# A change to a kernel

A Trainium2 kernel in Tile. Each change is traced through the code before it is run; then its result is given, and at the end why.

## The inputs

From the reference program:

~~~python
D_MODEL = 1024
BATCH = 1
SEQ = 4096
DEPTH = 1
ATTN_WIDTH = D_MODEL // 2
HGRN_WIDTH = D_MODEL - ATTN_WIDTH
MIX_WIDTH = ATTN_WIDTH + HGRN_WIDTH
ATTN_HEAD_DIM = 64
ATTN_HEADS = ATTN_WIDTH // ATTN_HEAD_DIM
HGRN_EXPAND = 128
HGRN_HEADS = HGRN_WIDTH // HGRN_EXPAND
DILATED_PATTERNS = ((128, 1), (512, 4), (2048, 16))
ATTN_BLOCK = 128
ROPE_THETA = 500000.0
ROPE_DIMS = ATTN_HEAD_DIM // 4
HGRN_CHUNK = 64
NORM_EPS = 1e-6
IN_COLS = 4 * ATTN_WIDTH + 4 * HGRN_WIDTH
kernel_name = "hymba_dilated_attn_hgrn2_hybrid"
_first_inputs = setup_inputs
_narrow_inputs = setup_inputs
_drawn_inputs = setup_inputs
def setup_inputs(seed: int = 0) -> dict:
    key = jax.random.key(seed)
    ks = jax.random.split(key, 10)
    x = jax.random.normal(ks[0], (BATCH, SEQ, D_MODEL), jnp.float32)
    offset = jax.random.randint(ks[1], (BATCH, 1), 0, 4096, dtype=jnp.int32)
    positions = (offset + jnp.arange(SEQ, dtype=jnp.int32)[None, :]).astype(jnp.int32)
    w_in = jax.random.normal(ks[2], (DEPTH, D_MODEL, IN_COLS), jnp.float32) * D_MODEL ** -0.5
    w_out = jax.random.normal(ks[3], (DEPTH, MIX_WIDTH, D_MODEL), jnp.float32) * MIX_WIDTH ** -0.5
    mix_norm_w = 1.0 + 0.02 * jax.random.normal(ks[4], (DEPTH, D_MODEL), jnp.float32)
    attn_out_norm_w = 1.0 + 0.02 * jax.random.normal(ks[5], (DEPTH, ATTN_WIDTH), jnp.float32)
    hgrn_out_norm_w = 1.0 + 0.02 * jax.random.normal(ks[6], (DEPTH, HGRN_WIDTH), jnp.float32)
    hgrn_lb_raw = 0.1 * jax.random.normal(ks[7], (DEPTH + 1, HGRN_WIDTH), jnp.float32)
    final_norm_w = 1.0 + 0.02 * jax.random.normal(ks[8], (D_MODEL,), jnp.float32)
    return {"x": x, "positions": positions, "w_in": w_in, "w_out": w_out,
            "mix_norm_w": mix_norm_w, "attn_out_norm_w": attn_out_norm_w,
            "hgrn_out_norm_w": hgrn_out_norm_w, "hgrn_lb_raw": hgrn_lb_raw,
            "final_norm_w": final_norm_w}
def setup_inputs(seed=0):
    import zlib
    import numpy as np
    out = dict(_first_inputs(seed))
    spreads = {}
    factors = {}
    for name, (base, spread) in spreads.items():
        noise = np.random.default_rng([zlib.crc32(name.encode()), seed]).standard_normal(out[name].shape)
        drawn = base * np.exp(spread * noise) if base else spread * noise
        out[name] = __import__('jax').numpy.asarray(drawn.astype(out[name].dtype))
    for name, factor in factors.items():
        out[name] = (out[name] * factor).astype(out[name].dtype)
    return out
def setup_inputs(seed=0):
    out = dict(_narrow_inputs(seed))
    wider = {'mix_norm_w': 3.6,
     'attn_out_norm_w': 8.65,
     'hgrn_out_norm_w': 8.59,
     'hgrn_lb_raw': 12.0,
     'final_norm_w': 3.37}
    for name, times in wider.items():
        mean = out[name].mean()
        out[name] = (mean + times * (out[name] - mean)).astype(out[name].dtype)
    return out
def setup_inputs(seed=0):
    import zlib
    import numpy as np
    out = dict(_drawn_inputs(seed))
    spreads = {}
    factors = {}
    for name, (base, spread) in spreads.items():
        noise = np.random.default_rng([zlib.crc32(name.encode()), seed]).standard_normal(out[name].shape)
        drawn = base * np.exp(spread * noise) if base else spread * noise
        out[name] = __import__('jax').numpy.asarray(drawn.astype(out[name].dtype))
    for name, factor in factors.items():
        out[name] = (out[name] * factor).astype(out[name].dtype)
    return out
~~~

## The kernel

This version passes the check below.

~~~python
from contextlib import ExitStack
import numpy as np
import concourse.bacc as bacc
import concourse.bass as bass
import concourse.tile as tile
from concourse import mybir
from concourse._compat import with_exitstack
from concourse.bass_utils import run_bass_kernel_spmd
F32 = mybir.dt.float32
F32R = mybir.dt.float32r
I32 = mybir.dt.int32
U8 = mybir.dt.uint8
AF = mybir.ActivationFunctionType
ALU = mybir.AluOpType
AX = mybir.AxisListType
PSUM = bass.MemoryType.PSUM
DRAM = bass.MemoryType.DRAM
S = 4096
D = 1024
NB = 32
KT = 8
NH = 8
EPS = 1e-6
NEG = -1e30
TWO_PI = 6.283185307179586
C1 = 6.28125
C2 = float(np.float32(1.9353071795e-03))
C3 = TWO_PI - C1 - C2
MAGIC = 12582912.0
BIG = 1.0e19
ORDER = ["A0", "A1", "A2", "A3", "H0", "H1", "H2", "H3"]
def cols(t, r, d, j, n, p=slice(None)):
    return t[p].rearrange("p (g r u) -> p r g u", r=d, u=8)[:, r, 16 * j : 16 * (j + n)]
@with_exitstack
def layer(ctx: ExitStack, tc: tile.TileContext, x, xT, xP, pos, w_in, w_out, nw, anw, hnw, lbraw, fnw,
          ident_in, mask_in, trih_in, invf_in, out):
    nc = tc.nc
    V, A, G, T = nc.vector, nc.scalar, nc.gpsimd, nc.tensor
    dma = nc.sync.dma_start
    const = ctx.enter_context(tc.tile_pool(name="const", bufs=1))
    dram = ctx.enter_context(tc.tile_pool(name="scratch", bufs=1, space=DRAM))
    qk_d = [dram.tile([128, 4, S], F32, name=f"qk_d{p}") for p in range(4)]
    v_d = [dram.tile([S, 2, 128], F32, name=f"v_d{p}") for p in range(4)]
    xh_d = [dram.tile([4, 128, 1024], F32, name=f"xh_d{t}") for t in range(NB // 2)]
    sg_d = dram.tile([S, 512], F32, name="sg_d")
    y_d = dram.tile([S, D], F32, name="y_d")
    ml_d = dram.tile([NH, 2, 2, S], F32, name="ml_d")
    omlb_d = dram.tile([1, 512], F32, name="omlb_d")
    rstd_d = dram.tile([1, S], F32, name="rstd_d")
    ident = const.tile([128, 128], F32, name="ident")
    mask = const.tile([128, 3, 256], F32, name="mask")
    caus = const.tile([128, 128], U8, name="caus")
    nwt = const.tile([128, KT], F32, name="nwt")
    nnwt = const.tile([128, KT], F32, name="nnwt")
    mid = ExitStack()
    wp = mid.enter_context(tc.tile_pool(name="wp", bufs=8))
    xp = mid.enter_context(tc.tile_pool(name="xp", bufs=2))
    one = ExitStack()
    p1p = one.enter_context(tc.tile_pool(name="p1p", bufs=2))
    ssq = p1p.tile([128, NB], F32, name="ssq", bufs=1)
    rstd = p1p.tile([128, NB], F32, name="rstd", bufs=1)
    rcos = p1p.tile([128, NB, 16], F32, name="rcos", bufs=1)
    rsin = p1p.tile([128, NB, 16], F32, name="rsin", bufs=1)
    rstdn = const.tile([128, NB], F32, name="rstdn")
    dma(nwt, nw)
    V.tensor_scalar(nnwt, nwt, -1.0, None, op0=ALU.mult)
    def rotary_tables():
        su = p1p.tile([128, 2, 512], F32, name="C", bufs=3).rearrange("p g c -> p (g c)")
        ang, kk, wrap = (su[:, 256 * i : 256 * (i + 1)].rearrange("p (b e) -> p b e", e=8) for i in range(3))
        pf, inv, pt = su[:, 768 : 768 + NB], su[:, 800:808], su[:, 832 : 832 + NB].bitcast(I32)
        dma(pt, pos)
        dma(inv, invf_in)
        V.tensor_copy(pf, pt)
        V.tensor_tensor(ang, pf.unsqueeze(2).to_broadcast([128, NB, 8]), inv.unsqueeze(1).to_broadcast([128, NB, 8]),
                        op=ALU.mult)
        V.tensor_scalar(kk, ang, 1.0 / TWO_PI, MAGIC, op0=ALU.mult, op1=ALU.add)
        V.tensor_scalar(kk, kk, MAGIC, None, op0=ALU.subtract)
        for c in (C1, C2, C3):
            V.scalar_tensor_tensor(ang, kk, -c, ang, op0=ALU.mult, op1=ALU.add)
        lim = 3.1415925
        V.tensor_scalar(kk, ang, TWO_PI / 4, None, op0=ALU.add)
        V.tensor_scalar(wrap, kk, TWO_PI / 2, -TWO_PI, op0=ALU.is_gt, op1=ALU.mult)
        V.tensor_tensor(kk, kk, wrap, op=ALU.add)
        for t in (ang, kk):
            V.tensor_scalar(t, t, lim, -lim, op0=ALU.min, op1=ALU.max)
        A.activation(rsin[:, :, 8:16], ang, AF.Sin)
        V.tensor_scalar(rsin[:, :, 0:8], rsin[:, :, 8:16], -1.0, None, op0=ALU.mult)
        for n in range(2):
            A.activation(rcos[:, :, 8 * n : 8 * n + 8], kk, AF.Sin)
    def constants():
        trih = p1p.tile([128, 128], F32, name="trih", tag="gvA", bufs=1)
        for t, src in ((ident, ident_in), (mask, mask_in), (trih, trih_in)):
            dma(t, src)
        V.tensor_scalar(caus, trih, 0.0, None, op0=ALU.is_gt)
    def lower_bounds():
        lb = p1p.tile([4, 2, 128], F32, name="lb", tag="sg")
        mx = p1p.tile([4, 128], F32, name="lbm", bufs=1)
        dma(lb, lbraw.rearrange("t (h e) -> h t e", h=4))
        V.tensor_max(mx, lb[:, 0], lb[:, 1])
        for t in range(2):
            V.tensor_sub(lb[:, t], lb[:, t], mx)
        A.activation(lb, lb, AF.Exp)
        V.tensor_add(mx, lb[:, 0], lb[:, 1])
        V.reciprocal(mx, mx)
        V.tensor_mul(mx, mx, lb[:, 1])
        dma(omlb_d.rearrange("o (h e) -> (o h) e", h=4), mx)
    def rsqrt(pool, u, n, scale, eps, tag):
        m = pool.tile([128, n], F32, name=tag + "m")
        V.tensor_scalar(m, u, scale, eps, op0=ALU.mult, op1=ALU.add)
        r = pool.tile([128, n], F32, name=tag + "r")
        A.activation(r, m, AF.Ln)
        A.activation(r, r, AF.Exp, scale=-0.5)
        q = pool.tile([128, n], F32, name=tag + "q")
        V.tensor_mul(q, r, r)
        V.tensor_mul(q, q, m)
        V.tensor_scalar(q, q, -0.5, 1.5, op0=ALU.mult, op1=ALU.add)
        V.tensor_mul(r, r, q)
        return r
    def after(i, j):
        tc.add_manual_dep(i.ins, j.ins.name, mybir.DependencyInfo(mybir.DependencyClass.NoSync, mybir.DependencyReason.DATA),
                          reason="order of accumulation groups in a bank")
    def fetch_w(g, k, rp, tag, bufs):
        raw = rp.tile([128, 512], F32, name=tag, bufs=bufs)
        dma(raw, w_in[g, k])
        return raw
    def load_w(g, raws=()):
        for k in range(KT):
            raw = raws[k] if k < len(raws) else fetch_w(g, k, xp, "raw", 3)
            hi = wp.tile([128, 512], F32R, name="whi", bufs=8)
            lo = wp.tile([128, 512], F32R, name="wlo", bufs=8)
            for c, s in ((slice(0, 128), nnwt), (slice(128, 512), nwt)):
                A.activation(hi[:, c], raw[:, c], AF.Copy, scale=s[:, k : k + 1])
                V.scalar_tensor_tensor(lo[:, c], raw[:, c], s[:, k : k + 1], hi[:, c].bitcast(F32),
                                       op0=ALU.mult, op1=ALU.subtract)
            yield hi, lo
    def split_tile(src, lo_eng, pool, tag, bufs):
        t = pool.tile([128, 1024], F32R, name=tag, bufs=bufs)
        hi, lo = t[:, 0:512], t[:, 512:1024]
        A.activation(hi, src, AF.Copy)
        lo_eng.tensor_tensor(lo, src, hi.bitcast(F32), op=ALU.subtract)
        return t
    def parts(t):
        return t[:, 0:512], t[:, 512:1024]
    def project(X, W):
        ps = ps_t.tile([128, 512], F32, name="att")
        for k in range(KT):
            hi, lo = X[k // 4]
            c = slice((k % 4) * 128, (k % 4 + 1) * 128)
            whi, wlo = W[k]
            T.matmul(ps, hi[:, c], whi, start=(k == 0), stop=False)
            T.matmul(ps, hi[:, c], wlo, start=False, stop=False)
            T.matmul(ps, lo[:, c], whi, start=False, stop=(k == KT - 1))
        return ps
    def load_pair(t, g):
        res = []
        with tc.high_priority():
            for q in range(4):
                if g == 4:
                    raw = xp.tile([128, 512], F32, name="raw", bufs=3)
                    dma(raw, xP[t, :, q * 512 : (q + 1) * 512])
                    xs = split_tile(raw, G, xp, "xs", 5)
                    dma(xh_d[t][q], xs.bitcast(F32))
                else:
                    xs = xp.tile([128, 1024], F32R, name="xs", bufs=5)
                    dma(xs.bitcast(F32), xh_d[t][q])
                res.append(parts(xs))
        return res
    def accumulate(groups):
        first = None
        for k in range(KT):
            for g, (o, pairs) in enumerate(groups):
                for n, (l, r) in enumerate(pairs(k)):
                    m = T.matmul(o, l, r, start=first is None, stop=(k == KT - 1 and g == len(groups) - 1 and n == 2))
                    if first is None:
                        first = m
                    elif k == 0 and n == 0:
                        after(m, first)
    def project_T(X, W):
        ps = ps_p.tile([128, 512], F32, name="proj")
        def pairs(c):
            def f(k):
                xs = slice(k % 2 * 256, k % 2 * 256 + 256)
                (xh, xl), (wh, wl) = X[k // 2], W[k]
                return (wh[:, c], xh[:, xs]), (wh[:, c], xl[:, xs]), (wl[:, c], xh[:, xs])
            return f
        accumulate([(ps[:, 256 * n : 256 * (n + 1)], pairs(slice(128 * n, 128 * (n + 1)))) for n in range(2)])
        return ps
    def project_N(X, W):
        ps = ps_p.tile([128, 512], F32, name="proj")
        def pairs(n):
            def f(k):
                a = k % 2 * 256 + n * 128
                xs, c = slice(a, a + 128), slice(256, 512)
                (xh, xl), (wh, wl) = X[k // 2], W[k]
                return (xh[:, xs], wh[:, c]), (xh[:, xs], wl[:, c]), (xl[:, xs], wh[:, c])
            return f
        accumulate([(ps[:, 256 * n : 256 * (n + 1)], pairs(n)) for n in range(2)])
        return ps
    def row_stats(t):
        s2 = p1p.tile([128, 2, 2], F32, name="s2")
        for i in range(2):
            for h in range(2):
                xr = xp.tile([128, 512], F32, name="raw", bufs=3)
                dma(xr, x[(2 * t + i) * 128 : (2 * t + i + 1) * 128, h * 512 : (h + 1) * 512])
                A.activation(xr, xr, AF.Square, accum_out=s2[:, i, h : h + 1])
        V.tensor_add(ssq[:, 2 * t : 2 * t + 2], s2[:, :, 0], s2[:, :, 1])
        r = rsqrt(p1p, ssq[:, 2 * t : 2 * t + 2], 2, 1.0 / D, EPS, "rs")
        V.tensor_copy(rstd[:, 2 * t : 2 * t + 2], r)
    def sigm(e):
        V.tensor_scalar(e, e, BIG, 1.0, op0=ALU.min, op1=ALU.add)
        A.activation(e, e, AF.Ln)
        A.activation(e, e, AF.Exp, scale=-1.0)
    def attn_rows(P, b, C, gv):
        bs = slice(b * 128, (b + 1) * 128)
        t2 = p1p.tile([128, 2, 4, 16], F32, name="rot")
        c = C[:, :, 0:256].rearrange("p g (q e) -> p g q e", q=4)
        for n in range(2):
            sn = rsin[:, b : b + 1, 8 * n : 8 * n + 8].unsqueeze(1).to_broadcast([128, 2, 4, 8])
            V.tensor_mul(t2[:, :, :, 8 * n : 8 * n + 8], c[:, :, :, 8 - 8 * n : 16 - 8 * n], sn)
        c16 = c[:, :, :, 0:16]
        V.tensor_mul(c16, c16, rcos[:, b : b + 1, :].unsqueeze(1).to_broadcast([128, 2, 4, 16]))
        V.tensor_add(c16, c16, t2)
        hl = p1p.tile([128, 2, 2, 128], F32R, name="hl")
        rv = C[:, :, 256:384].rearrange("p g (q e) -> p g q e", q=2)
        V.tensor_copy(hl[:, :, :, 0:64], rv)
        G.tensor_tensor(hl[:, :, :, 64:128], rv, hl[:, :, :, 0:64].bitcast(F32), op=ALU.subtract)
        for g in range(2):
            dma(v_d[2 * P + g][bs], hl[:, g].bitcast(F32))
        pt_ = ps_x.tile([128, 512], F32, name="tr")
        for g in range(2):
            for q in range(2):
                T.transpose(pt_[:, g * 256 + q * 128 : g * 256 + (q + 1) * 128], C[:, g, q * 128 : (q + 1) * 128], ident)
        st = p1p.tile([128, 2, 4, 128], F32R, name="stk")
        p4 = pt_.rearrange("p (g n c) -> p g n c", g=2, n=2)
        A.activation(st[:, :, 0:2], p4, AF.Copy)
        V.tensor_sub(st[:, :, 2:4], p4, st[:, :, 0:2].bitcast(F32))
        for g in range(2):
            dma(qk_d[2 * P + g][:, :, bs], st[:, g].bitcast(F32))
        e = p1p.tile([128, 2, 128], F32, name="sg")
        A.activation(e, C[:, :, 384:512], AF.Exp, scale=-1.0)
        sigm(e)
        V.tensor_mul(e, e, C[:, :, 384:512])
        V.tensor_mul(e, e, gv)
        dma(sg_d[bs, P * 256 : (P + 1) * 256], e.rearrange("p g c -> p (g c)"))
    hst = {}
    def load_vec(pool, p):
        c = slice(p * 128, (p + 1) * 128)
        v0 = pool.tile([128, 128], F32, name="gv0H", bufs=1)
        dma(v0, hnw[:, c].partition_broadcast(128))
        v1 = pool.tile([128, 2], F32, name="gv1", bufs=2)
        dma(v1[:, 0:1], omlb_d[:, c].rearrange("o c -> c o"))
        V.tensor_scalar(v1[:, 1:2], v1[:, 0:1], -1.0, None, op0=ALU.mult)
        return v0, v1
    def hgrn_gates(t, ps):
        omlb, nomlb = hvec[1][:, 0:1], hvec[1][:, 1:2]
        rb = hp.tile([128, 256], F32, name="hrb", bufs=1)
        dma(rb, rstd_d[:, t * 256 : (t + 1) * 256].partition_broadcast(128))
        z = hp.tile([128, 2, 256], F32, name="hz", bufs=1)
        e = hp.tile([128, 2, 256], F32, name="he", bufs=1)
        V.tensor_tensor(z, ps.rearrange("p (a c) -> p a c", a=2), rb.unsqueeze(1).to_broadcast([128, 2, 256]), op=ALU.mult)
        A.activation(e, z, AF.Exp, scale=-1.0)
        sigm(e)
        G.tensor_tensor(z[:, 1], z[:, 1], e[:, 1], op=ALU.mult)
        cum = hp.tile([128, 256], F32, name="hcum", bufs=1)
        A.activation(cum, e[:, 0], AF.Ln, scale=nomlb, bias=1.0)
        V.tensor_tensor_scan(cum, keep, cum, 0.0, op0=ALU.mult, op1=ALU.add)
        c2 = cum.rearrange("p (n c) -> p n c", n=2)
        V.scalar_tensor_tensor(c2, c2[:, :, 127:128].to_broadcast([128, 2, 128]), -0.5, c2, op0=ALU.mult, op1=ALU.add)
        ea = hp.tile([128, 256], F32, name="hea", bufs=2)
        A.activation(ea, cum, AF.Exp)
        A.activation(cum, cum, AF.Exp, scale=-1.0)
        qd = hp.tile([128, 256], F32, name="hqd", bufs=2)
        G.tensor_tensor(qd, z[:, 1], ea, op=ALU.mult)
        kd = hp.tile([128, 256], F32, name="hkd", bufs=2)
        V.scalar_tensor_tensor(kd, e[:, 0], omlb, cum, op0=ALU.mult, op1=ALU.mult)
        return qd, kd, ea
    def hgrn_values(t, ps):
        n0 = 2 * t % 4
        if n0 == 0:
            hst["gv"] = hp.tile([128, 4, 256], F32, name="hgv", bufs=2)
            hst["ss"] = hp.tile([128, 4], F32, name="hss", bufs=2)
        gv = hst["gv"][:, n0 : n0 + 2]
        for n in range(2):
            b = 2 * t + n
            A.activation(gv[:, n], ps[:, 256 * n : 256 * (n + 1)], AF.Copy, scale=rstdn[:, b : b + 1])
        e = hp.tile([128, 2, 128], F32, name="heg", bufs=1)
        A.activation(e, gv[:, :, 0:128], AF.Exp, scale=-1.0)
        sigm(e)
        G.tensor_tensor(gv[:, :, 0:128], gv[:, :, 0:128], e, op=ALU.mult)
        G.tensor_tensor(gv[:, :, 0:128], gv[:, :, 0:128], hvec[0].unsqueeze(1).to_broadcast([128, 2, 128]), op=ALU.mult)
    def hgrn_block(hh, b, qd, kd, g):
        st = hst
        vo = st["gv"][:, b % 4, 128:256]
        p = ps_h.tile([128, 512], F32, name=f"hp{b % 2 + 1}")
        T.transpose(p[:, 0:128], kd, ident)
        k = hp.tile([128, 128], F32, name="hk", bufs=2)
        A.activation(k, p[:, 0:128], AF.Copy)
        T.matmul(p[0:64, 0:128], kd[:, 0:64], qd, start=True, stop=True)
        T.matmul(p[64:128, 64:128], kd[:, 64:128], qd[:, 64:128], start=True, stop=True)
        att = atts[b % 2]
        V.copy_predicated(att, caus, p[:, 0:128])
        kv = T.matmul(p[:, 128:256], k, vo, start=True, stop=True)
        po = p[:, 256:384]
        o1 = T.matmul(po, att, vo, start=True, stop=(b == 0))
        after(o1, kv)
        if b > 0:
            sp = hp.tile([128, 128], F32, name="hs", bufs=2)
            V.tensor_scalar(sp, st["R"], st["g"], g, op0=ALU.mult, op1=ALU.mult)
            T.matmul(po, qd, sp, start=False, stop=True)
        R = hp.tile([128, 128], F32, name="hR", bufs=2)
        if b > 0:
            V.tensor_add(R, p[:, 128:256], sp)
        else:
            V.tensor_copy(R, p[:, 128:256])
        st["R"], st["g"] = R, g
        A.activation(vo, po, AF.Copy)
        A.activation(p[:, 384:512], vo, AF.Square, accum_out=st["ss"][:, b % 4 : b % 4 + 1])
        if b % 4 == 3:
            r = rsqrt(hp, st["ss"], 4, 1.0 / 128, EPS, "hr")
            gv = st["gv"]
            for i in range(4):
                V.scalar_tensor_tensor(gv[:, i, 128:256], gv[:, i, 128:256], r[:, i : i + 1], gv[:, i, 0:128],
                                       op0=ALU.mult, op1=ALU.mult)
            b0 = b - 3
            yv = y_d[b0 * 128 : (b0 + 4) * 128, 512 + hh * 128 : 512 + (hh + 1) * 128].rearrange("(i r u) c -> i u r c", r=16, u=8)
            for i in range(4):
                dma(yv[i], gv[:, i, 128:256])
    def load_qk(h, c0, n):
        cs = slice(c0, c0 + n)
        qk = qk_d[h // 2][64 * (h % 2) : 64 * (h % 2) + 64]
        for t, u0, u1 in ((KH, 1, 1), (KL, 3, 3), (QS, 0, 2)):
            dma(t[0:64, cs].bitcast(F32), qk[:, u0, cs])
            dma(t[64:128, cs].bitcast(F32), qk[:, u1, cs])
    def queries(d, r, j0):
        if d == 1:
            return QS[:, 128 * j0 : 128 * (j0 + 4)]
        q = tp.tile([128, 512], F32R, name="qc", bufs=2)
        if d == 16:
            v = QS.rearrange("p (g r u) -> p r g u", r=16, u=8)[:, r : r + 2]
            G.tensor_copy(q.rearrange("p (r g u) -> p r g u", r=2, u=8), v)
        else:
            G.tensor_copy(q.rearrange("p (g u) -> p g u", u=8), cols(QS, r, d, j0, 4))
        return q
    def score(h, d, r, j0, q, ml, loc):
        ps = ps_t.tile([128, 512], F32, name="att")
        pt = tp.tile([128, 512], F32, name="pt", bufs=5)
        off = 0
        parts = []
        for j in (j0, j0 + 1):
            nk = 2 if j else 1
            o = ps[:, off : off + 128 * nk]
            ks = (r, d, j - nk + 1, nk)
            T.matmul(o, q[:, j % 2 * 128 : (j % 2 + 1) * 128], cols(KH, *ks), start=True, stop=False)
            T.matmul(o, q[:, j % 2 * 128 : (j % 2 + 1) * 128], cols(KL, *ks), start=False, stop=True)
            parts.append((j, nk, o, off))
            off += 128 * nk
        for j, nk, o, off in parts:
            if d == 1:
                m, l = ml[:, 0, j, 2:3], ml[:, 1, j, 2:3]
            else:
                c = j * d + r
                m, l = ml[:, 0, c : c + 1], ml[:, 1, c : c + 1]
            p_ = pt[:, off : off + 128 * nk]
            V.tensor_tensor_reduce(out=p_, in0=o, in1=mask[:, (1, 4, 16).index(d), 256 - 128 * nk : 256], scale=-0.125, scalar=3e38,
                                   op0=ALU.add, op1=ALU.min, accum_out=m)
            A.activation(p_, p_, AF.Exp, scale=-1.0, bias=m, accum_out=l)
            for k in range(nk):
                loc[(j - nk + 1 + k, j)] = pt[:, off + 128 * k : off + 128 * (k + 1)]
    def flip(d, j0, nb, loc):
        units = [(k, q) for k in (j0, j0 + 1) for q in (k, k + 1) if q < nb]
        w = 128 * len(units)
        ps = ps_t.tile([128, 512], F32, name="att")
        for n, u in enumerate(units):
            T.transpose(ps[:, n * 128 : (n + 1) * 128], loc[u], ident)
        ph = tp.tile([128, 512], F32R, name="ph", bufs=4)
        pl = tp.tile([128, 512], F32R, name="pl", bufs=4)
        A.activation(ph[:, :w], ps[:, :w], AF.Copy)
        V.tensor_sub(pl[:, :w], ps[:, :w], ph[:, :w].bitcast(F32))
        return {u: (ph, pl, n * 128) for n, u in enumerate(units)}
    def weigh(seq, out):
        po = ps_o.tile([128, 512], F32, name="po")
        steps = [(v, pp[:, o : o + 128 * n], c, n) for (v, (ph, pl, o), c, n) in seq for pp in (ph, pl)]
        for s, (v, rh, c, n) in enumerate(steps):
            T.matmul(po[:, 128 * c : 128 * (c + n)], v, rh, start=(s == 0), stop=(s == len(steps) - 1))
        return po
    def other(po, o, c=slice(0, 512)):
        t = tp.tile([128, 512], F32, name="pot", bufs=2)
        A.activation(t[o : o + 64, c], po[64 - o : 128 - o, c], AF.Copy)
        return t[o : o + 64, c]
    def exchange(h, di, ml, nat):
        d = (16, 4)[di]
        md = ml_d[h, di]
        ps = ps_t.tile([64, 128], F32, name="att")
        T.transpose(ps, ml.rearrange("i q c -> i (q c)"), ident)
        mt = tp.tile([64, 128], F32, name="mt", tag="mr", bufs=1)
        V.tensor_copy(mt, ps)
        for q in range(2):
            if d == 16:
                mv = md[q].rearrange("(j g r u) -> j r g u", g=16, r=d, u=8)
                for j in range(2):
                    dma(mv[j], mt[32 * q + 16 * j : 32 * q + 16 * (j + 1)].rearrange("r (g u) -> r g u", u=8))
            else:
                mv = md[q].rearrange("(j g r u) -> r j g u", g=16, r=d, u=8)
                for r in range(d):
                    dma(mv[r], mt[32 * q + r : 32 * (q + 1) : d].rearrange("j (g u) -> j g u", u=8))
        mr = tp.tile([32, 2, 128], F32, name="mr", tag="mr", bufs=1)
        dma(mr, md.rearrange("q (b i) -> b q i", i=128))
        return mr
    def arrive(di, mr, nat):
        ps = ps_t.tile([128, 2, 32], F32, name="att")
        for q in range(2):
            T.transpose(ps[:, q], mr[:, q], ident[0:32, 0:32])
        V.tensor_copy(nat[:, :, :, di], ps)
    def head(h):
        p, i = h // 2, h % 2
        nat = tp.tile([128, 2, NB, 3], F32, name="nat", bufs=2)
        pend = []
        for di, d in enumerate((16, 4, 1)):
            nb = NB // d
            sv = v_d[p].rearrange("(j g r u) q c -> r j g u q c", g=16, r=d, u=8)
            ml = nat if d == 1 else tp.tile([128, 2, NB], F32, name="ml", bufs=1)
            loc = {}
            ready = []
            for r in range(d):
                loc[r] = {}
                for j in range(0, nb, 2):
                    ready.append(("s", r, j))
            flips = [(r, j, min(j + 2, nb - 2)) for r in range(d) for j in range(0, nb, 2)]
            fl, carry, grp = {}, None, []
            vh = None
            for n in range(len(ready) + 2):
                if n < len(ready):
                    _, r, j = ready[n]
                    if n % 2 == 0:
                        qc = queries(d, r, j)
                    score(h, d, r, j, qc[:, 256 * (n % 2) : 256 * (n % 2 + 1)], ml, loc[r])
                    yield 1.0
                done = n - 2
                while flips and flips[0][0] * (nb // 2) + flips[0][2] // 2 <= done:
                    r, j, _ = flips.pop(0)
                    first = (j % 4 == 0) if d != 16 else (r % 2 == 0)
                    if first:
                        vh = tp.tile([128, 4, 128], F32R, name="vh", bufs=3)
                        if d == 16:
                            for n2 in range(4):
                                dma(vh[:, n2].bitcast(F32), sv[r + n2 // 2, n2 % 2, :, :, i, :])
                        elif d == 4:
                            for n2 in range(4):
                                dma(vh[:, n2].bitcast(F32), sv[r, j + n2, :, :, i, :])
                        else:
                            dma(vh.bitcast(F32), v_d[p][j * 128 : (j + 4) * 128, i, :].rearrange("(j p) c -> p j c", p=128))
                        fl = {}
                    f = flip(d, j, nb, loc[r])
                    fl.update({(r,) + u: x for u, x in f.items()})
                    yield 1.0
                    if first:
                        continue
                    if d == 16:
                        r0 = r - 1
                        seq = [(vh[:, 2 * n2], fl[(r0 + n2, 0, 0)], 2 * n2, 2) for n2 in range(2)]
                        seq += [(vh[:, 2 * n2 + 1], fl[(r0 + n2, 1, 1)], 2 * n2 + 1, 1) for n2 in range(2)]
                        po = weigh(seq, None)
                        pv = po.rearrange("p (r g u) -> p r g u", r=2, u=8)
                        V.tensor_tensor(OA[0:64].rearrange("p (g r u) -> p r g u", r=16, u=8)[:, r0 : r0 + 2],
                                        pv[0:64], other(po, 0).rearrange("p (r g u) -> p r g u", r=2, u=8), op=ALU.add)
                        yield 1.0
                        continue
                    j0 = j - 2
                    if j0 == 0:
                        carry = None
                    seq = [(vh[:, n2], fl[(r, j0 + n2, j0 + n2)], n2, 2) for n2 in (0, 2, 1)]
                    seq.append((vh[:, 3], fl[(r, j0 + 3, j0 + 3)], 3, 1))
                    if carry is not None:
                        seq.append(carry + (0, 1))
                    po = weigh(seq, None)
                    if j0 + 4 < nb:
                        carry = (vh[:, 3], fl[(r, j0 + 3, j0 + 4)])
                    if d == 4:
                        V.tensor_tensor(cols(OA, r, 4, j0, 4, slice(64, 128)), po[64:128].rearrange("p (g u) -> p g u", u=8),
                                        other(po, 64).rearrange("p (g u) -> p g u", u=8), op=ALU.add)
                        yield 1.0
                        continue
                    g = j0 // 4
                    if g % 2 == 0:
                        o1 = tp.tile([128, 512], F32, name="o1", bufs=2)
                    c1 = slice(256 * (g % 2), 256 * (g % 2 + 1))
                    for e, c in ((0, slice(0, 256)), (64, slice(256, 512))):
                        V.tensor_tensor(o1[e : e + 64, c1], po[e : e + 64, c], other(po, e, c), op=ALU.add)
                    if h + 1 < NH and g:
                        load_qk(h + 1, 512 * (g - 1), 512)
                        if g == 7:
                            load_qk(h + 1, 512 * g, 512)
                    yield 1.0
                    if g % 2:
                        yield from finish(h, 4 * (g - 1), o1, nat)
                if di and n == 3:
                    arrive(di - 1, pend.pop(), nat)
            if d != 1:
                pend.append(exchange(h, di, ml, nat))
    def finish(h, b0, o1, nat):
        bs = slice(b0 * 128, (b0 + 8) * 128)
        sg = tp.tile([128, 8, 64], F32, name="sgt", bufs=1)
        dma(sg, sg_d[bs, 64 * h : 64 * h + 64].rearrange("(i p) c -> p i c", p=128))
        nm, ls = nat[:, 0, b0 : b0 + 8], nat[:, 1, b0 : b0 + 8]
        top = tp.tile([128, 8], F32, name="top", bufs=1)
        V.tensor_reduce(top, nm, axis=AX.X, op=ALU.min)
        wt = tp.tile([128, 8, 3], F32, name="wt", bufs=1)
        V.tensor_sub(wt, top.unsqueeze(2).to_broadcast([128, 8, 3]), nm)
        A.activation(wt, wt, AF.Exp)
        dw = tp.tile([128, 8, 3], F32, name="dw", bufs=1)
        V.tensor_mul(dw, wt, ls)
        den = tp.tile([128, 8], F32, name="den", bufs=1)
        V.reduce_sum(den, dw, axis=AX.X)
        V.tensor_mul(den, den, den)
        pr = tp.tile([128, 8, 3, 64], F32, name="pr", bufs=1)
        for u in range(4):
            ps = ps_t.tile([128, 2, 3, 64], F32, name="att")
            b = u // 2 * 4 + u % 2
            for n in range(2):
                c = slice((b0 + b + 2 * n) * 128, (b0 + b + 2 * n + 1) * 128)
                T.transpose(ps[:, n, 0:2].rearrange("p a b -> p (a b)"), OA[:, c], ident)
            T.transpose(ps[:, :, 2], o1[:, u * 128 : (u + 1) * 128], ident)
            bs2 = slice(b, b + 3, 2)
            V.tensor_tensor(pr[:, bs2], ps, wt[:, bs2].unsqueeze(3).to_broadcast([128, 2, 3, 64]), op=ALU.mult)
            yield 1.0
        num = pr[:, :, 1]
        G.tensor_tensor(num, pr[:, :, 0], num, op=ALU.add)
        G.tensor_tensor(num, num, pr[:, :, 2], op=ALU.add)
        sq = pr[:, :, 0]
        A.activation(sq, num, AF.Square)
        ss = tp.tile([128, 8], F32, name="nss", bufs=1)
        V.reduce_sum(ss, sq, axis=AX.X)
        V.scalar_tensor_tensor(ss, den, 64 * EPS, ss, op0=ALU.mult, op1=ALU.add)
        r = rsqrt(tp, ss, 8, 1.0 / 64, 0.0, "nr")
        G.tensor_tensor(num, num, r.unsqueeze(2).to_broadcast([128, 8, 64]), op=ALU.mult)
        G.tensor_tensor(num, num, sg, op=ALU.mult)
        dma(y_d[bs, 64 * h : 64 * h + 64].rearrange("(i p) c -> p i c", p=128), num)
        yield 0.5
    HEAD_COST = 48 * 2 + 24 + 4 * 4.5
    def attention():
        for c0 in range(0, S, 1024):
            load_qk(0, c0, 1024)
            yield 0.0
        for h in range(NH):
            yield from head(h)
    def take(budget):
        while budget > 0 and queue:
            c = next(queue[0], None)
            if c is None:
                queue.pop(0)
            else:
                budget -= c
        return budget
    psq = ExitStack()
    ps_m = psq.enter_context(tc.tile_pool(name="ps_m", bufs=5, space=PSUM))
    ps_x = psq.enter_context(tc.tile_pool(name="ps_x", bufs=3, space=PSUM))
    w1 = one.enter_context(tc.tile_pool(name="w1", bufs=20))
    def plain_w(P, j):
        res = []
        for k in range(4):
            raw = fetch_w(2 * P, 4 * j + k, xp, "raw", 3)
            hi = wp.tile([128, 512], F32R, name="whi", bufs=8)
            lo = wp.tile([128, 512], F32R, name="wlo", bufs=8)
            s = nwt[:, 4 * j + k : 4 * j + k + 1]
            A.activation(hi, raw, AF.Copy, scale=s)
            V.scalar_tensor_tensor(lo, raw, s, hi.bitcast(F32), op0=ALU.mult, op1=ALU.subtract)
            res.append((hi, lo))
        return res
    def summed_w(P, W):
        W.update({n: [None] * 4 for n in ("T1", "T2", "T3", "T4", "B22")})
        for k in range(4):
            B = []
            for j in range(2):
                tag, shape, bufs, dt = ("stk", [128, 2, 4, 128], 2, F32R) if 2 * k + j in (3, 4) else ("C", [128, 2, 512], 3, F32)
                r = p1p.tile(shape, dt, name=tag, bufs=bufs)
                if dt == F32R:
                    r = r.rearrange("p n q c -> p n (q c)").bitcast(F32)
                s = nwt[:, 4 * j + k : 4 * j + k + 1]
                for n in range(2):
                    dma(r[:, n], w_in[2 * P + n, 4 * j + k])
                    A.activation(r[:, n], r[:, n], AF.Copy, scale=s)
                B += [r[:, 0], r[:, 1]]
            b11, b12, b21, b22 = B
            def unit(name, src):
                W[name][k] = parts(split_tile(src, V, w1, "tw", 20))
            unit("B22", b22)
            V.tensor_tensor(b11, b12, b11, op=ALU.subtract)
            t2 = p1p.tile([128, 512], F32, name="tmp", bufs=2)
            V.tensor_tensor(t2, b22, b11, op=ALU.subtract)
            unit("T2", t2)
            unit("T1", b11)
            V.tensor_tensor(b12, b22, b12, op=ALU.subtract)
            unit("T3", b12)
            V.tensor_tensor(b21, b21, t2, op=ALU.subtract)
            unit("T4", b21)
    def load_unit(t, then=None):
        a, X = {}, {}
        for i, j in ((0, 0), (1, 0), (1, 1), (0, 1)):
            a[i, j] = p1p.tile([128, 512], F32, name="xr", bufs=5)
            dma(a[i, j], xT[2 * t + i, :, j * 512 : (j + 1) * 512])
        def split(name, src, eng):
            X[name] = parts(split_tile(src, eng, *((p1p, "ss", 3) if name in ("S2", "S3", "S4") else (xp, "xs", 5))))
        split("A11", a[0, 0], V)
        if then:
            then()
        s1 = p1p.tile([128, 512], F32, name="tmp", bufs=2)
        G.tensor_tensor(s1, a[1, 1], a[1, 0], op=ALU.add)
        s2 = p1p.tile([128, 512], F32, name="tmp", bufs=2)
        G.tensor_tensor(s2, s1, a[0, 0], op=ALU.subtract)
        split("S2", s2, V)
        split("A12", a[0, 1], G)
        split("S1", s1, G)
        V.tensor_tensor(a[1, 0], a[0, 0], a[1, 0], op=ALU.subtract)
        split("S3", a[1, 0], G)
        G.tensor_tensor(s2, a[0, 1], s2, op=ALU.subtract)
        split("S4", s2, G)
        split("A22", a[1, 1], G)
        return X
    def half(ps, X, W, start=True):
        for k in range(4):
            c = slice(k * 128, (k + 1) * 128)
            (hi, lo), (whi, wlo) = X, W[k]
            T.matmul(ps, hi[:, c], whi, start=start and k == 0, stop=False, skip_group_check=not start)
            T.matmul(ps, hi[:, c], wlo, start=False, stop=False, skip_group_check=not start)
            T.matmul(ps, lo[:, c], whi, start=False, stop=(k == 3), skip_group_check=not start)
    def plain_products(t, X, W, C0, third=True):
        pa = ps_m.tile([128, 512], F32, name="m")
        half(pa, X["A11"], W["B11"])
        u2 = p1p.tile([128, 512], F32, name="u2", bufs=2)
        A.activation(u2, pa, AF.Copy)
        pe = None
        if third:
            pe = ps_m.tile([128, 512], F32, name="m")
            half(pe, X["S4"], W["B22"])
        half(pa, X["A12"], W["B21"], start=False)
        A.activation(C0[:, 0], pa, AF.Copy, scale=rstd[:, 2 * t : 2 * t + 1])
        return u2, pe
    def unit_rows(P, t, X, W, gv, C0, begun):
        u2, pe = begun
        b0, b1 = 2 * t, 2 * t + 1
        C1 = p1p.tile([128, 2, 512], F32, name="C", bufs=3)
        if pe is None:
            pe = ps_m.tile([128, 512], F32, name="m")
            half(pe, X["S4"], W["B22"])
        pb = ps_m.tile([128, 512], F32, name="m")
        half(pb, X["S2"], W["T2"])
        V.tensor_tensor(u2, pb, u2, op=ALU.add)
        pc = ps_m.tile([128, 512], F32, name="m")
        half(pc, X["S1"], W["T1"])
        u4 = p1p.tile([128, 512], F32, name="u4", bufs=1)
        V.tensor_tensor(u4, pc, u2, op=ALU.add)
        V.tensor_tensor(C0[:, 1], pe, u4, op=ALU.add)
        A.activation(C0[:, 1], C0[:, 1], AF.Copy, scale=rstd[:, b0 : b0 + 1])
        pd = ps_m.tile([128, 512], F32, name="m")
        half(pd, X["S3"], W["T3"])
        V.tensor_tensor(C1[:, 1], pd, u4, op=ALU.add)
        half(pd, X["A22"], W["T4"], start=False)
        V.tensor_tensor(C1[:, 0], pd, u2, op=ALU.add)
        A.activation(C1, C1, AF.Copy, scale=rstd[:, b1 : b1 + 1])
        attn_rows(P, b0, C0, gv)
        attn_rows(P, b1, C1, gv)
    def row_tile():
        return p1p.tile([128, 2, 512], F32, name="C", bufs=3)
    rotary_tables()
    W = {"B11": plain_w(0, 0)}
    def tables_done():
        tc.strict_bb_all_engine_barrier()
        A.preload_act_table_set("natural_log_exp_and_others")
    X = load_unit(0, tables_done)
    W["B21"] = plain_w(0, 1)
    summed_w(0, W)
    constants()
    for P in range(2):
        if P:
            W = {"B11": plain_w(1, 0), "B21": plain_w(1, 1)}
            summed_w(1, W)
        gv = p1p.tile([128, 2, 128], F32, name="gvA", bufs=1)
        dma(gv, anw[:, P * 256 : (P + 1) * 256].rearrange("o (g c) -> o g c", g=2).partition_broadcast(128))
        early = None
        for t in range(NB // 2):
            if not P and t != 1:
                row_stats(t)
            if early:
                C0, begun = early
                early = None
            else:
                C0 = row_tile()
                begun = plain_products(t, X, W, C0)
            Xn = load_unit((t + 1) % (NB // 2)) if (P, t) != (1, NB // 2 - 1) else None
            if (P, t) == (0, 0):
                row_stats(1)
                C0n = row_tile()
                early = C0n, plain_products(1, Xn, W, C0n, third=False)
            unit_rows(P, t, X, W, gv, C0, begun)
            X = Xn
            if (P, t) == (0, 3):
                lower_bounds()
            if (P, t) == (1, 2):
                pr_ = ps_x.tile([128, 512], F32, name="tr")
                T.transpose(pr_[0:32, 0:128], rstd, ident)
                rr = p1p.tile([32, 128], F32, name="rr", bufs=1)
                V.tensor_copy(rr.rearrange("b (u r) -> b r u", r=16), pr_[0:32, 0:128].rearrange("b (r u) -> b r u", u=8))
                T.transpose(pr_[:, 128:160], rr, ident[0:32, 0:32])
                V.tensor_copy(rstdn, pr_[:, 128:160])
                dma(rstd_d.rearrange("o (b p) -> (o b) p", p=128), rr)
    one.close()
    psq.close()
    ps_p = ctx.enter_context(tc.tile_pool(name="ps_p", bufs=1, space=PSUM))
    ps_t = ctx.enter_context(tc.tile_pool(name="ps_t", bufs=4, space=PSUM))
    ps_o = ctx.enter_context(tc.tile_pool(name="ps_o", bufs=1, space=PSUM))
    ps_h = ctx.enter_context(tc.tile_pool(name="ps_h", bufs=1, space=PSUM))
    two = ExitStack()
    big = two.enter_context(tc.tile_pool(name="big", bufs=1))
    tp = two.enter_context(tc.tile_pool(name="tp", bufs=2))
    QS = big.tile([128, S], F32R, name="QS")
    KH = big.tile([128, S], F32R, name="KH")
    KL = big.tile([128, S], F32R, name="KL")
    OA = big.tile([128, S], F32, name="OA")
    queue = [attention()]
    rate = NH * HEAD_COST / (4 * NB - 20)
    left = 0.0
    three = ExitStack()
    hp = three.enter_context(tc.tile_pool(name="hp", bufs=1))
    atts = []
    for i in range(2):
        t = hp.tile([128, 128], F32, name=f"att{i}", bufs=1)
        V.memset(t, 0.0)
        atts.append(t)
    keep = hp.tile([128, 256], F32, name="keep", bufs=1)
    V.memset(keep, 1.0)
    V.memset(keep[:, 0:256:128], 0.0)
    X = load_pair(0, 4)
    W = list(load_w(4))
    for _ in range(4):
        next(queue[0])
    for g in range(4, 8):
        hvec = load_vec(hp, g - 4)
        for t in range(NB // 2):
            qd, kd, ea = hgrn_gates(t, project_T(X, W))
            hgrn_values(t, project_N(X, W))
            if (g, t) != (7, NB // 2 - 1):
                X = load_pair((t + 1) % (NB // 2), g + (t + 1) // (NB // 2))
            for n in range(2):
                c = slice(128 * n, 128 * (n + 1))
                hgrn_block(g - 4, 2 * t + n, qd[:, c], kd[:, c], ea[:, 128 * n + 127 : 128 * n + 128])
                left = take(left + rate)
        if g < 7:
            W = list(load_w(g + 1))
    def fetch_wo(n, k, rp, tag, bufs):
        raw = rp.tile([128, 512], F32, name=tag, bufs=bufs)
        dma(raw, w_out[k * 128 : (k + 1) * 128, n * 512 : (n + 1) * 512])
        return raw
    def split_wo(raw, hi, lo):
        A.activation(hi, raw, AF.Copy)
        V.tensor_sub(lo, raw, hi.bitcast(F32))
        return hi, lo
    def load_y(b):
        res = []
        for hf in range(2):
            yt = xp.tile([128, 512], F32, name="raw", bufs=3)
            dma(yt, y_d[b * 128 : (b + 1) * 128, hf * 512 : (hf + 1) * 512])
            pt_ = ps_h.tile([128, 512], F32, name=f"hp{hf + 1}")
            for k in range(4):
                c = slice(k * 128, (k + 1) * 128)
                T.transpose(pt_[:, c], yt[:, c], ident)
            res.append(parts(split_tile(pt_, V, xp, "xs", 5)))
        return res
    WO = [[], []]
    for k in range(KT):
        raw = fetch_wo(0, k, xp, "raw", 3)
        WO[0].append(split_wo(raw, wp.tile([128, 512], F32R, name="whi", bufs=8), wp.tile([128, 512], F32R, name="wlo", bufs=8)))
    three.close()
    fp = two.enter_context(tc.tile_pool(name="fp", bufs=2))
    raws = [fetch_wo(1, k, fp, "woraw", 4) for k in range(4)]
    fnwt = fp.tile([128, D], F32, name="fnwt", bufs=1)
    dma(fnwt, fnw.partition_broadcast(128))
    take(10 ** 9)
    Y = [load_y(0), load_y(1)]
    ps0 = [project(Y[0], WO[0]), project(Y[1], WO[0])]
    w1hi = big.tile([128, S], F32R, name="w1hi", tag="QS")
    w1lo = big.tile([128, S], F32R, name="w1lo", tag="KH")
    xr4 = big.tile([128, S], F32, name="xr4", tag="KL")
    for k in range(KT):
        raw = raws[k] if k < 4 else fetch_wo(1, k, fp, "woraw", 4)
        c = slice(k * 512, (k + 1) * 512)
        WO[1].append(split_wo(raw, w1hi[:, c], w1lo[:, c]))
    xrs = {}
    def residual(b, n, ps):
        if b not in xrs:
            xrs[b] = xr4[:, b % 4 * D : (b % 4 + 1) * D]
            dma(xrs[b], x[b * 128 : (b + 1) * 128, :])
        cn = slice(n * 512, (n + 1) * 512)
        V.tensor_add(xrs[b][:, cn], ps, xrs[b][:, cn])
    def final_norm(b):
        xr = xrs.pop(b)
        ss = fp.tile([128, 2], F32, name="fss")
        for n in range(2):
            sq = fp.tile([128, 512], F32, name="fsq")
            A.activation(sq, xr[:, n * 512 : (n + 1) * 512], AF.Square, accum_out=ss[:, n : n + 1])
        V.tensor_add(ss[:, 0:1], ss[:, 0:1], ss[:, 1:2])
        r = rsqrt(fp, ss[:, 0:1], 1, 1.0 / D, EPS, "fr")
        V.scalar_tensor_tensor(xr, xr, r, fnwt, op0=ALU.mult, op1=ALU.mult)
        dma(out[b * 128 : (b + 1) * 128, :].rearrange("(u r) c -> r u c", r=16), xr)
    for b in range(2):
        residual(b, 0, ps0[b])
    for b in range(2):
        residual(b, 1, project(Y[b], WO[1]))
        final_norm(b)
    Yn = load_y(2)
    for b in range(2, NB):
        Yb, Yn = Yn, load_y(b + 1) if b + 1 < NB else None
        for n in range(2):
            residual(b, n, project(Yb, WO[n]))
        final_norm(b)
    two.close()
    mid.close()
def kernel(x, positions, w_in, w_out, mix_norm_w, attn_out_norm_w, hgrn_out_norm_w, hgrn_lb_raw, final_norm_w):
    f = np.float32
    xs = np.ascontiguousarray(x[0])
    xc = np.ascontiguousarray(xs.reshape(NB, 8, 16, D).transpose(0, 2, 1, 3)).reshape(S, D)
    xT = np.ascontiguousarray(xc.reshape(NB, 128, KT, 128).transpose(0, 3, 2, 1)).reshape(NB, 128, D)
    idx = []
    for name in ORDER:
        p = int(name[1])
        if name[0] == "A":
            for t in range(4):
                idx.append(np.arange(128) + 512 * t + 128 * p)
        else:
            for t in (1, 0, 3, 2):
                idx.append(np.arange(128) + 2048 + 512 * t + 128 * p)
    idx = np.concatenate(idx)
    w = np.ascontiguousarray(w_in[0][:, idx].reshape(KT, 128, 8, 512).transpose(2, 0, 1, 3))
    i = np.arange(128)
    ms = []
    for m in (16, 4, 1):
        n = m * (i // (8 * m) * 8 + i % 8) + i // 8 % m
        for lower in (False, True):
            ms.append(np.where((n[:, None] >= n[None, :]) if lower else (n[:, None] <= n[None, :]), 0.0, NEG).astype(f))
    arrays = {
        "x": xc,
        "xT": xT,
        "xP": np.ascontiguousarray(xs.reshape(NB // 2, 256, KT, 128).transpose(0, 3, 2, 1)).reshape(NB // 2, 128, 2 * D),
        "pos": np.ascontiguousarray(positions[0].reshape(NB, 8, 16).transpose(2, 1, 0).reshape(128, NB)),
        "w_in": w,
        "w_out": np.ascontiguousarray(w_out[0]),
        "nw": np.ascontiguousarray(mix_norm_w[0].reshape(KT, 128).T),
        "anw": np.ascontiguousarray(attn_out_norm_w[0].reshape(1, 512)),
        "hnw": np.ascontiguousarray(hgrn_out_norm_w[0].reshape(1, 512)),
        "lbraw": np.ascontiguousarray(hgrn_lb_raw),
        "fnw": np.ascontiguousarray(final_norm_w.reshape(1, D)),
        "ident_in": np.eye(128, dtype=f),
        "mask_in": np.concatenate(ms, axis=1).reshape(128, 3, 256),
        "trih_in": ((i[:, None] <= i[None, :]) - 0.5).astype(f),
        "invf_in": np.tile((f(500000.0) ** (-np.arange(8, dtype=f) * f(0.125))).astype(f), (128, 1)),
    }
    nc = bacc.Bacc("TRN2", target_bir_lowering=False, num_devices=1)
    args = [nc.dram_tensor(n, a.shape, mybir.dt.from_np(a.dtype), kind="ExternalInput").ap() for n, a in arrays.items()]
    o = nc.dram_tensor("out", (S, D), F32, kind="ExternalOutput").ap()
    with tile.TileContext(nc, schedule_with_timeline_sim=True) as tc:
        layer(tc, *args, o)
    r = run_bass_kernel_spmd(nc, [arrays], core_ids=[0])
    return r.results[0]["out"].reshape(1, S, D)
~~~

## The check

Each version is built for the chip and then run in the instruction-level simulator with its race detector on. The run must end, and the outputs must be finite and agree with the reference within bounds. A version can fail by a data race, a semaphore race, a deadlock, NaN or inf, wrong values, a read of memory that it has not written, or a refusal by the build. The simulator fills memory that was never written with NaN and refuses most reads of bytes that still belong to an earlier tile. Tile gives a tile its slot at its first write; tiles of one tag take their slots in the order in which the code first writes them, while other ready work may be reordered; a deadlock over slots is found when the kernel is built. The race detector takes semaphore waits and drains, with what follows from them, as order. Queue order serves between TensorE's matmuls and transposes, except in the row-tile case below; on another engine it does not order a compute instruction's write after an earlier compute instruction's read, whatever the distance. It also counts as data races, when nothing orders them, two engines on one PSUM bank and 32-partition quadrant, reads included; two matmuls from different row tiles of one tiling mode into one bank and quadrant; and two Pool instructions in which different Q7 cores both read or both write the same 16 partitions, the cores being counted from each operand's start partition. A wait on an engine's compute instruction covers its earlier compute instructions. Most reads of SBUF or PSUM bytes last written under another tensor's name are refused, padding included.

## Change 1, to the kernel above

~~~diff
--- before.py
+++ after.py
@@ -288,40 +288,54 @@
         sigm(e)
         G.tensor_tensor(gv[:, :, 0:128], gv[:, :, 0:128], e, op=ALU.mult)
         G.tensor_tensor(gv[:, :, 0:128], gv[:, :, 0:128], hvec[0].unsqueeze(1).to_broadcast([128, 2, 128]), op=ALU.mult)
-    def hgrn_block(hh, b, qd, kd, g):
-        st = hst
-        vo = st["gv"][:, b % 4, 128:256]
-        p = ps_h.tile([128, 512], F32, name=f"hp{b % 2 + 1}")
-        T.transpose(p[:, 0:128], kd, ident)
-        k = hp.tile([128, 128], F32, name="hk", bufs=2)
-        A.activation(k, p[:, 0:128], AF.Copy)
-        T.matmul(p[0:64, 0:128], kd[:, 0:64], qd, start=True, stop=True)
-        T.matmul(p[64:128, 64:128], kd[:, 64:128], qd[:, 64:128], start=True, stop=True)
-        att = atts[b % 2]
-        V.copy_predicated(att, caus, p[:, 0:128])
-        kv = T.matmul(p[:, 128:256], k, vo, start=True, stop=True)
-        po = p[:, 256:384]
-        o1 = T.matmul(po, att, vo, start=True, stop=(b == 0))
-        after(o1, kv)
-        if b > 0:
-            sp = hp.tile([128, 128], F32, name="hs", bufs=2)
-            V.tensor_scalar(sp, st["R"], st["g"], g, op0=ALU.mult, op1=ALU.mult)
-            T.matmul(po, qd, sp, start=False, stop=True)
-        R = hp.tile([128, 128], F32, name="hR", bufs=2)
-        if b > 0:
-            V.tensor_add(R, p[:, 128:256], sp)
-        else:
-            V.tensor_copy(R, p[:, 128:256])
-        st["R"], st["g"] = R, g
-        A.activation(vo, po, AF.Copy)
-        A.activation(p[:, 384:512], vo, AF.Square, accum_out=st["ss"][:, b % 4 : b % 4 + 1])
-        if b % 4 == 3:
+    def hgrn_pair(hh, t, qd, kd, ea):
+        st, n0 = hst, 2 * t % 4
+        p = ps_h.tile([128, 512], F32, name="hp1")
+        both = [slice(128 * n, 128 * (n + 1)) for n in range(2)]
+        vo = [st["gv"][:, n0 + n, 128:256] for n in range(2)]
+        for c in both:
+            T.transpose(p[:, c], kd[:, c], ident)
+        k = hp.tile([128, 256], F32, name="hk", bufs=1)
+        A.activation(k, p[:, 0:256], AF.Copy)
+        for c in both:
+            T.matmul(p[0:64, c], kd[:, c.start : c.start + 64], qd[:, c], start=True, stop=True)
+        for c in both:
+            T.matmul(p[64:128, c.start + 64 : c.stop], kd[:, c.start + 64 : c.stop], qd[:, c.start + 64 : c.stop],
+                     start=True, stop=True)
+        V.copy_predicated(att.rearrange("p (n c) -> p n c", n=2), caus.unsqueeze(1).to_broadcast([128, 2, 128]),
+                          p[:, 0:256].rearrange("p (n c) -> p n c", n=2))
+        last = None
+        for n, c in enumerate(both):
+            last = T.matmul(p[:, 256 + 128 * n : 384 + 128 * n], k[:, c], vo[n], start=True, stop=True)
+        for n, c in enumerate(both):
+            b = 2 * t + n
+            if b:
+                sp = hp.tile([128, 128], F32, name="hs", bufs=2)
+                V.tensor_scalar(sp, st["R"], st["g"], ea[:, c.stop - 1 : c.stop], op0=ALU.mult, op1=ALU.mult)
+            m = T.matmul(p[:, c], att[:, c], vo[n], start=True, stop=(b == 0))
+            after(m, last)
+            last = m
+            if b:
+                last = T.matmul(p[:, c], qd[:, c], sp, start=False, stop=True)
+                after(last, m)
+            R = hp.tile([128, 128], F32, name="hR", bufs=2)
+            kv = p[:, 256 + 128 * n : 384 + 128 * n]
+            if b:
+                V.tensor_add(R, kv, sp)
+            else:
+                V.tensor_copy(R, kv)
+            st["R"], st["g"] = R, ea[:, c.stop - 1 : c.stop]
+        vo2 = st["gv"][:, n0 : n0 + 2, 128:256]
+        A.activation(vo2, p[:, 0:256].rearrange("p (n c) -> p n c", n=2), AF.Copy)
+        for n in range(2):
+            A.activation(k[:, 0:128], vo[n], AF.Square, accum_out=st["ss"][:, n0 + n : n0 + n + 1])
+        if n0 == 2:
             r = rsqrt(hp, st["ss"], 4, 1.0 / 128, EPS, "hr")
             gv = st["gv"]
             for i in range(4):
                 V.scalar_tensor_tensor(gv[:, i, 128:256], gv[:, i, 128:256], r[:, i : i + 1], gv[:, i, 0:128],
                                        op0=ALU.mult, op1=ALU.mult)
-            b0 = b - 3
+            b0 = 2 * t - 2
             yv = y_d[b0 * 128 : (b0 + 4) * 128, 512 + hh * 128 : 512 + (hh + 1) * 128].rearrange("(i r u) c -> i u r c", r=16, u=8)
             for i in range(4):
                 dma(yv[i], gv[:, i, 128:256])
@@ -705,7 +719,7 @@
                 dma(rstd_d.rearrange("o (b p) -> (o b) p", p=128), rr)
     one.close()
     psq.close()
-    ps_p = ctx.enter_context(tc.tile_pool(name="ps_p", bufs=1, space=PSUM))
+    ps_p = ctx.enter_context(tc.tile_pool(name="ps_p", bufs=2, space=PSUM))
     ps_t = ctx.enter_context(tc.tile_pool(name="ps_t", bufs=4, space=PSUM))
     ps_o = ctx.enter_context(tc.tile_pool(name="ps_o", bufs=1, space=PSUM))
     ps_h = ctx.enter_context(tc.tile_pool(name="ps_h", bufs=1, space=PSUM))
@@ -721,11 +735,8 @@
     left = 0.0
     three = ExitStack()
     hp = three.enter_context(tc.tile_pool(name="hp", bufs=1))
-    atts = []
-    for i in range(2):
-        t = hp.tile([128, 128], F32, name=f"att{i}", bufs=1)
-        V.memset(t, 0.0)
-        atts.append(t)
+    att = hp.tile([128, 256], F32, name="att", bufs=1)
+    V.memset(att, 0.0)
     keep = hp.tile([128, 256], F32, name="keep", bufs=1)
     V.memset(keep, 1.0)
     V.memset(keep[:, 0:256:128], 0.0)
@@ -740,10 +751,9 @@
             hgrn_values(t, project_N(X, W))
             if (g, t) != (7, NB // 2 - 1):
                 X = load_pair((t + 1) % (NB // 2), g + (t + 1) // (NB // 2))
-            for n in range(2):
-                c = slice(128 * n, 128 * (n + 1))
-                hgrn_block(g - 4, 2 * t + n, qd[:, c], kd[:, c], ea[:, 128 * n + 127 : 128 * n + 128])
-                left = take(left + rate)
+            left = take(left + rate)
+            hgrn_pair(g - 4, t, qd, kd, ea)
+            left = take(left + rate)
         if g < 7:
             W = list(load_w(g + 1))
     def fetch_wo(n, k, rp, tag, bufs):
@@ -759,7 +769,7 @@
         for hf in range(2):
             yt = xp.tile([128, 512], F32, name="raw", bufs=3)
             dma(yt, y_d[b * 128 : (b + 1) * 128, hf * 512 : (hf + 1) * 512])
-            pt_ = ps_h.tile([128, 512], F32, name=f"hp{hf + 1}")
+            pt_ = ps_p.tile([128, 512], F32, name="proj")
             for k in range(4):
                 c = slice(k * 128, (k + 1) * 128)
                 T.transpose(pt_[:, c], yt[:, c], ident)
~~~

### Trace

1. Hunks in order.
- Hunk 1 replaces `hgrn_block` (one 128-row block, PSUM tag `hp1` or `hp2`) by `hgrn_pair` (two blocks in one `hp1` bank). Columns 0:256 hold transposes, then scores, then outputs; columns 256:512 hold the two k·v products. `hk` goes from [128,128] × 2 buffers to [128,256] × 1. The Square scratch moves from PSUM to `k`. One masked copy covers both blocks.
- Hunk 2: `ps_p` goes from 1 buffer to 2.
- Hunk 3: `atts` (two [128,128]) becomes one `att` [128,256].
- Hunk 4: `take` runs once before and once after the pair.
- Hunk 5: `load_y` puts its transposes in `ps_p` tag `proj`.

2. Space. PSUM before: `ps_p` 1, `ps_t` 4, `ps_o` 1, `ps_h` 2 tags × 1, in total 8 banks. After: 2 + 4 + 1 + 1 = 8. In SBUF, `hk` was 2 × 512 B and is 1 × 1024 B; `att` was 2 × 512 B and is 1024 B. Nothing grows.

3. Names. Is `att` bound when `hgrn_pair` runs? `att = hp.tile(...)` stands in `layer` before the group loop, so the closure finds it. No use of `hgrn_block`, `atts` or `hp2` remains. `V.memset(att, 0.0)` writes all 256 columns before the first predicated copy, so the masked-out half is zero.

4. Transposes and `k`. `T.transpose(p[:, c], kd[:, c], ident)` fills 0:128 and 128:256. `A.activation(k, p[:, 0:256], AF.Copy)` reads both, so k[:, c] is the transposed kd block. The score matmuls overwrite columns that the copy read, so they wait for it. No transpose can therefore follow a score.

5. Scores. For c = 128:256 the first matmul writes p[0:64, 128:256] from kd[:, 128:192] and qd[:, 128:256]. The second writes p[64:128, 192:256] from kd[:, 192:256] and qd[:, 192:256]. Is p[64:128, 128:192] unwritten when read? It still holds the finite transpose, and `caus` is 1 only for row <= column, so rows 64-127 at local columns 0-63 are masked. The same holds for block 0. All contractions use 128 partitions, so there is a single row tile. Each score is a whole group by itself, so cleared bits cost nothing.

6. The masked copy. Output [128,2,128] in SBUF, mask `caus` with a zero step in the middle dimension, data in PSUM. Only one tensor input is in PSUM, which satisfies the Trainium skill's PSUM page for VectorE. Both SBUF operands start at partition 0. Two free dimensions fit an engine pattern. The mask dtype is still U8, and a zero step on a read names valid bytes of `caus`. The printed lines give no cause for refusal, though the builder's own shape test for this instruction is not printed.

7. Accumulation groups. The Trainium skill's PSUM page says a start clears the written bits of the whole bank over the quadrants touched, so a stray start between `m` and the `qd`·`sp` matmul would turn the add into an overwrite. Starts in the bank are: 2 transposes, 4 scores, kv0, kv1, m0, m1.
- Transposes and scores: m0 overwrites p[:, 0:128] after the masked copy read it, and that copy reads all the scores. They are all earlier.
- kv1: `after(m, last)` with `last` = kv1 puts m0 behind it.
- m1: on entering n = 1, `last` is the accumulating matmul of block 0, so m1 starts after it. For t = 0, b = 0 there is no accumulation and `last` is m0.
- Accumulation of block 1 follows m1 by `after(last, m)` and by the same columns.

8. kv0 has no `after` edge to m0 or to kv1. Can it slip between m0 and its accumulation? kv0 needs k and vo[0]; kv1 needs k and vo[1]. In `hgrn_values` the ACT writes `gv[:, n]` come for n = 0 then n = 1, both from one `proj` bank. Bank tracking makes both wait for the TensorE work in that bank, so vo[0] is not later than vo[1]. kv0 is earlier in code order than kv1 and m0, and Tile keeps the queue order of TensorE instructions in one bank of `p`. m0 waits for kv1 and for the masked copy, so kv0 leaves first. No printed line raises kv1 or m0 above kv0.

9. VectorE against TensorE in the bank. `V.tensor_add(R, kv, sp)` reads columns 256:384 while m1 will write 128:256. These are different columns in one bank. Tile serializes two engines in one PSUM bank, so the order is m0, accumulation 0, R0 read, m1, accumulation 1, R1 read. sp1 needs R0, accumulation 1 needs sp1, and nothing in R0 needs m1. The added edges all point forward in code order, so no cycle forms.

10. Recurrence by hand. At t = 0: b = 0 copies R0 = kv0 and sets g to ea[:, 127:128]. At b = 1, sp = R0 · ea[127] · ea[255], and R1 = kv1 + sp. At t = 1, b = 2 uses R1, old ea[255] and new ea[127]. This is the same product as before. `hea` has 2 buffers; ea of t = 2 needs the slot of t = 0, whose last reader is sp in pair 1, earlier in code. `hR` and `hs` with 2 buffers turn over in the same sequence as before. At t = 15, b = 30 and 31. The next group starts at b = 0 and ignores the old state.

11. Output. `A.activation(vo2, p[:, 0:256]...)` writes vo for both blocks after kv and m have read it; those are tracked reads of `gv`. Moving this after both blocks does not harm block 1, because vo[1] is still the value when kv1 and m1 read it.

12. Square scratch. `A.activation(k[:, 0:128], vo[n], AF.Square, ...)` overwrites k after kv0 has read it. Is that a write after a cross-engine read? Yes, and Tile tracks it on tile `k`; moreover vo2 follows m1, which follows kv1. The two Squares write the same bytes, and Tile tracks that overlap too. Sums go to columns n0 + n, that is 0, 1 then 2, 3. At n0 = 2, b0 = 2t − 2: 0 for t = 1 and 28 for t = 15. Correct.

13. Single buffers. `hp1`, `hk` and `att` each wait for the previous pair's last users. Those users need nothing from the next pair, so no slot cycle exists.

14. `take` still runs twice per t with the same rate. Early work touches only attention tiles already loaded by the four `next` calls and by tracked DRAM tiles, and the final `take(10 ** 9)` drains the rest.

15. `load_y` gets a `proj` bank, writes 4 transposes over 512 columns, and both split halves read it. Two slots serve two calls; their readers write `xs`, at most 4 live of 5. `project` uses `ps_t`, so there is no circular hold.

16. Weighing. The riskiest access is the start=True of kv0 sharing the bank with the open group of block 0. It is closed by kv0's place ahead of kv1 in code order and by `after(m, last)`. Next is the broadcast mask of step 6, which breaks no stated rule. The forecast is that the version passes.

Verdict before the run: it passes the check (chance of passing: 85 in 100).

### Result

The version passed the check. It also gave the right result on a Trainium2 chip.

## Why change 1 passed

A near version produced NaN or inf:

~~~text
NonfiniteError: dt.float32@hgv_7349_set+384:[[1024, 128], [1, 128]]_acted has 599 nonfinite elements, 3.656005859375%
~~~

From that version to this one:

~~~diff
--- before.py
+++ after.py
@@ -303,6 +303,6 @@
             T.matmul(p[64:128, c.start + 64 : c.stop], kd[:, c.start + 64 : c.stop], qd[:, c.start + 64 : c.stop],
                      start=True, stop=True)
-        for c in both:
-            V.copy_predicated(att[:, c], caus, p[:, c])
+        V.copy_predicated(att.rearrange("p (n c) -> p n c", n=2), caus.unsqueeze(1).to_broadcast([128, 2, 128]),
+                          p[:, 0:256].rearrange("p (n c) -> p n c", n=2))
         last = None
         for n, c in enumerate(both):
@@ -312,5 +312,5 @@
             if b:
                 sp = hp.tile([128, 128], F32, name="hs", bufs=2)
-                V.tensor_scalar(sp, st["R"], st["g"], None, op0=ALU.mult)
+                V.tensor_scalar(sp, st["R"], st["g"], ea[:, c.stop - 1 : c.stop], op0=ALU.mult, op1=ALU.mult)
             m = T.matmul(p[:, c], att[:, c], vo[n], start=True, stop=(b == 0))
             after(m, last)
~~~

The most delicate value is the carried state. `hgrn_gates` centres each 128-row sum (`-0.5`), so a block's last `ea` column holds only half its decay and the early columns lie near the reciprocal of that half, which is large where the decay is strong. Scaling by `st["g"]` supplies the previous block's half; `ea[:, c.stop - 1 : c.stop]` supplies the current half, which offsets the growth in `qd` before `T.matmul(p[:, c], qd[:, c], sp, start=False, ...)`. This rule comes from the code. With both factors the product equals that of the old `hgrn_block`.

The near version scaled by `st["g"]` alone. Its message names `hgv` at element 384 with row step 1024: 256 + 128, that is `vo[1]` of a pair with `n0` equal to 0. The message does not say which `t`, but `if b:` holds for every such block. 599 of 16384 elements is 3.656%. The suffix `_acted` points to an activation on it, likely the Square: a value above about 1.8e19 overflows fp32 when squared. The message does not print the values, so that magnitude is not run. The other differing lines only merge two masked copies over the same columns and do not change the arithmetic.

In the shared bank, `after(m, last)` keeps m0 behind kv1, and m1 behind block 0's accumulation.

The trace in hindsight. Step 10 decided the numerics: sp = R0 · ea[127] · ea[255], the old product, is exactly what the near version lost; the step did not say why both halves are needed. Step 7 closed the other real risk, the starts in one bank. Step 8 rested kv0's place ahead of m0 on code order within the bank of `p`; no `after` call ties them. Step 6 left the builder's shape test for the broadcast mask open; the pass settles that it is accepted, and the chip result was right.

To carry over. When a chunked recurrence with centred exponentials is rewritten, check that the carried state still gets both half-decays, the previous block's and the current one's, before it meets the centred queries.
